# A change to a kernel

A Trainium2 kernel in raw Bass. Each change is traced through the code before it is run; then its result is given, and at the end why.

## The inputs

From the reference program:

~~~python
D_MODEL = 1024
BATCH = 1
SEQ = 256
DEPTH = 1
PLE_DIM = 256
GLA_HEADS = 4
GLA_DK = 64
GLA_DV = 128
GLA_LOWRANK = 16
GLA_TAU = 16.0
GLA_CHUNK = 64
MOBA_HEADS = 4
MOBA_HD = 128
MOBA_BLOCK = 256
MOBA_TOPK = 3
MOBA_QBLOCK = 128
ROPE_THETA = 10000.0
D_FF = 4 * D_MODEL
EPS = 1e-6
GLA_QK_W = GLA_HEADS * GLA_DK
GLA_V_W = GLA_HEADS * GLA_DV
MOBA_W = MOBA_HEADS * MOBA_HD
MIX_W = GLA_V_W + MOBA_W
SPLIT_SIZES = (GLA_QK_W, GLA_QK_W, GLA_V_W, GLA_V_W, GLA_LOWRANK, MOBA_W, MOBA_W, MOBA_W)
IN_W = 2 * GLA_QK_W + 2 * GLA_V_W + GLA_LOWRANK + 3 * MOBA_W
kernel_name = "hymba_gla_moba_sqrelu_ple"
_drawn_inputs = setup_inputs
def setup_inputs(seed: int = 0) -> dict:
    key = jax.random.key(seed)
    ks = jax.random.split(key, 20)
    f32 = jnp.float32
    def nrm(k, shape, scale):
        return jax.random.normal(k, shape, f32) * scale
    def gain(k, shape):
        return 1.0 + 0.02 * jax.random.normal(k, shape, f32)
    L = DEPTH
    return {
        "x": nrm(ks[0], (BATCH, SEQ, D_MODEL), 1.0),
        "p": nrm(ks[1], (DEPTH, BATCH, SEQ, PLE_DIM), 1.0),
        "positions": jnp.broadcast_to(jnp.arange(SEQ, dtype=jnp.int32), (BATCH, SEQ)),
        "g_mix": gain(ks[2], (L, D_MODEL)),
        "w_in": nrm(ks[3], (L, D_MODEL, IN_W), D_MODEL ** -0.5),
        "w_gla_a2": nrm(ks[4], (L, GLA_LOWRANK, GLA_QK_W), GLA_LOWRANK ** -0.5),
        "b_gla_a": nrm(ks[5], (L, GLA_QK_W), 0.1),
        "g_gla_out": gain(ks[6], (L, GLA_DV)),
        "g_moba_q": gain(ks[7], (L, MOBA_HD)),
        "g_moba_k": gain(ks[8], (L, MOBA_HD)),
        "w_out": nrm(ks[9], (L, MIX_W, D_MODEL), MIX_W ** -0.5),
        "g_ffn": gain(ks[10], (L, D_MODEL)),
        "w_up": nrm(ks[11], (L, D_MODEL, D_FF), D_MODEL ** -0.5),
        "w_down": nrm(ks[12], (L, D_FF, D_MODEL), D_FF ** -0.5),
        "g_ple_gate": gain(ks[13], (L, D_MODEL)),
        "w_ple_gate": nrm(ks[14], (L, D_MODEL, D_MODEL), D_MODEL ** -0.5),
        "w_ple_proj": nrm(ks[15], (L, PLE_DIM, D_MODEL), PLE_DIM ** -0.5),
        "g_ple_emb": gain(ks[16], (L, D_MODEL)),
    }
def setup_inputs(seed=0):
    import zlib
    import numpy as np
    out = dict(_drawn_inputs(seed))
    spreads = {}
    factors = {'g_mix': 2.678,
     'b_gla_a': 3.147,
     'g_gla_out': 6.624,
     'g_moba_q': 8.0,
     'g_moba_k': 8.0,
     'g_ffn': 10.222,
     'g_ple_gate': 193.156,
     'g_ple_emb': 200.0}
    for name, (base, spread) in spreads.items():
        noise = np.random.default_rng([zlib.crc32(name.encode()), seed]).standard_normal(out[name].shape)
        drawn = base * np.exp(spread * noise) if base else spread * noise
        out[name] = __import__('jax').numpy.asarray(drawn.astype(out[name].dtype))
    for name, factor in factors.items():
        out[name] = (out[name] * factor).astype(out[name].dtype)
    return out
~~~

## The kernel

This version passes the check below. Parts that the changes do not touch are left out, as marked.

~~~python
import concourse.bass as bass
from concourse import mybir
from contextlib import ExitStack
F32 = mybir.dt.float32
F32R = mybir.dt.float32r
BF16 = mybir.dt.bfloat16
I32 = mybir.dt.int32
ACT = mybir.ActivationFunctionType
ALU = mybir.AluOpType
AXIS_X = mybir.AxisListType.X
P = 128
SEQ, D, D_FF, PLE = 256, 1024, 4096, 256
T = SEQ // P
KT = D // P
NW = 512
GROUPS = D_FF // NW
HEADS = 4
HD = 128
DK, DV = 64, 128
CHUNK = 64
LOWRANK = 16
TAU = 16.0
EPS = 1e-6
WARM_UP = 9
HALF = 1024
RAW, PAIRS = 8, 4
C_GQK, C_GV, C_GG, C_GA, C_MQ, C_MK, C_MV = 0, 512, 1024, 1536, 1552, 2064, 2576
GROUP_COLS = [C_MQ, C_MK, C_GQK, C_GG, C_GV, C_MV]
Z_MQ, Z_MK, Z_GQK, Z_GG, Z_GV, Z_MV = range(6)
H_PP = 4 * 5
H_GROUP = [0, 4, 8, 12, 16, H_PP + 2]
H_OUT = H_GROUP[5] + 4
H_UP0 = H_OUT + KT
H_LOOP = H_UP0 + 4
LOOP_HALVES = 8
H_DOWN_LAST = H_LOOP + LOOP_HALVES * (GROUPS - 1)
H_GATE = H_DOWN_LAST + 4
H_END = H_GATE + 8
TWO_PI = 6.283185307179586
PI_A = 6.28125
PI_B = 0.0019340515136719
PI_C = TWO_PI - PI_A - PI_B
ROUND = 12582912.0
HALF_PI = 1.5707963267948966
PI_BELOW = 3.1415925
MASKED = -1e30
T_BANK = [4, 4, 0]
def build(nc, x, p, positions, g_mix, w_in, w_a2, b_a, g_gla, g_mq, g_mk, w_out, g_ffn, w_up, w_down,
          g_gate, w_gate, w_pp, g_ple, inv_freq, out):
    ctx = ExitStack()
    with ctx:
        def sb(name, shape, dt=F32):
            return ctx.enter_context(nc.sbuf_tensor(name, shape, dt))
        def sem(name):
            return ctx.enter_context(nc.semaphore(name))
# ... lines 56 to 122 left out
        ps = ctx.enter_context(nc.psum_tensor("ps", [P, 8, NW], F32))
# ... lines 124 to 143 left out
        gains_T, gains_ready = sem("gains_T"), sem("gains_ready")
        x_T, act_hi_ready, act_lo_ready = sem("x_T"), sem("act_hi_ready"), sem("act_lo_ready")
        p_T, p_hi_ready, p_lo_ready = sem("p_T"), sem("p_hi_ready"), sem("p_lo_ready")
        ss_ready, ms_ready, rough_ready, rs_ready = sem("ss_ready"), sem("ms_ready"), sem("rough_ready"), sem("rs_ready")
# ... lines 148 to 166 left out
        h_ready, cols_done, last_half = sem("h_ready"), sem("cols_done"), sem("last_half")
        relu_done, squared, hidT_done, hid_hi, hid_lo = (
            sem("relu_done"), sem("squared"), sem("hidT_done"), sem("hid_hi"), sem("hid_lo"))
        gate_done, out_ready, stored = sem("gate_done"), sem("out_ready"), sem("stored")
        dve_chain, act_chain, pool_chain = sem("dve_chain"), sem("act_chain"), sem("pool_chain")
        def cols_half(w, k0, n0):
            return w[k0 * P:(k0 + 2) * P, bass.ds(n0, NW)].rearrange("(k p) n -> p k n", p=P)
        def rows_half(w, r0):
            return w[bass.ds(r0, P), :].rearrange("(k p) n -> p k n", p=P)
        def raw_slot(v, k):
            return w_raw[:, v % RAW, :].rearrange("p (k n) -> p k n", k=k)
        def halfmat(buf, v, k):
            return buf[:, v % PAIRS, :].rearrange("p (k n) -> p k n", k=k)
        block = ctx.enter_context(nc.Block())
        @block.sync
        def _(sp):
            def load(v, src):
                if v >= RAW:
                    sp.wait_ge(lo_done, v - RAW + 1)
                nc.sync.dma_start(raw_slot(v, src.shape[1]), src).then_inc(raw_ready[v % RAW], 16)
# ... lines 187 to 218 left out
            for j in range(4):
                load(H_UP0 + j, cols_half(w_up, 2 * j, 0))
            with sp.Fori(1, GROUPS) as g:
                for j in range(LOOP_HALVES):
                    v = H_LOOP + j
                    sp.wait_ge(lo_done, LOOP_HALVES * g + (v - RAW + 1 - LOOP_HALVES))
                    src = cols_half(w_up, 2 * j, g * NW) if j < 4 else rows_half(w_down, g * NW + ((j - 4) * P - NW))
                    nc.sync.dma_start(raw_slot(v, src.shape[1]), src).then_inc(raw_ready[v % RAW], 16)
            for j in range(4):
                load(H_DOWN_LAST + j, rows_half(w_down, (GROUPS - 1) * NW + j * P))
            for n in range(2):
                for j in range(4):
# ... lines 231 to 238 left out
        def _(act):
            def split(v):
                if v >= PAIRS:
                    act.wait_ge(half_used, v - PAIRS + 1)
                act.wait_ge(raw_ready[v % RAW], 16 * (v // RAW + 1))
                nc.scalar.activation(w_hi[:, v % PAIRS, :], w_raw[:, v % RAW, :], ACT.Copy).then_inc(hi_done, 1)
            links = [0]
            def link(ins):
                links[0] += 1
                ins.then_inc(act_chain, 1)
                act.wait_ge(act_chain, links[0])
            def rough_rsqrt(dst, src, s):
                link(nc.scalar.activation(dst, src, ACT.Ln))
                nc.scalar.activation(dst, dst, ACT.Exp, scale=-0.5).then_inc(s, 1)
            def group_out(i):
                act.wait_ge(half_used, H_GROUP[i] + 4)
                if i == 0:
                    act.wait_ge(rs_ready, 1)
                for t in range(T):
                    last = nc.scalar.activation(z[:, i, t, :], ps[:, 2 * (i % 2) + t, :], ACT.Copy, scale=rs[:, t:t + 1])
                last.then_inc(z_ready, 1)
            def high_transposed(i, b):
                act.wait_ge(x_T, 4 * i + b + 1)
                for k in range(2):
                    c = KT * i + 2 * b + k
                    last = nc.scalar.activation(act_hi[:, 2 * b + k, :], ps[:, T_BANK[i] + b, k * SEQ:(k + 1) * SEQ], ACT.Copy,
                                                scale=gains[:, c:c + 1])
                last.then_inc(act_hi_ready, 1)
            nc.scalar.dma_start(mix_rows[:, :], g_mix.rearrange("(k p) -> k p", p=P)).then_inc(mix_in, 16)
            nc.scalar.preload_act_table(ACT.Sin)
            act.wait_ge(gains_ready, 1)
            high_transposed(0, 0)
            split(0)
            high_transposed(0, 1)
            split(1)
            high_transposed(0, 2)
            high_transposed(0, 3)
            split(2)
            act.wait_ge(ga_in, 16)
            act.wait_ge(ga_zeros, 1)
            nc.scalar.activation(ga_pack[:, :, 0:LOWRANK], w_ga[:, :, :], ACT.Copy).then_inc(ga_hi_ready, 1)
            split(3)
            for t in range(T):
                nc.scalar.activation(scratch[:, t * D:(t + 1) * D], h[:, t, :], ACT.Square,
                                     accum_out=ss[:, t:t + 1]).then_inc(ss_ready, 1)
            act.wait_ge(ga_done, 1)
            nc.scalar.activation(ga_T[:, :], ps[0:2 * LOWRANK, 4, 0:SEQ], ACT.Copy).then_inc(ga_copied, 1)
            act.wait_ge(trig_arg, 1)
            nc.scalar.activation(sin_t[:, :], angle[:, :], ACT.Sin).then_inc(trig_ready, 1)
            nc.scalar.activation(cos_t[:, :], turns[:, :], ACT.Sin).then_inc(trig_ready, 1)
            nc.scalar.preload_act_table_set("natural_log_exp_and_others")
            act.wait_ge(ms_ready, 1)
            rough_rsqrt(rs[:, 0:T], ms[:, 0:T], rough_ready)
            act.wait_ge(p_T, 1)
            nc.scalar.activation(p_hi[:, :, :], ps[:, 2, :].rearrange("p (k s) -> p k s", k=2), ACT.Copy).then_inc(p_hi_ready, 1)
            split(4)
            split(5)
            act.wait_ge(neg_abs_ready, 1)
            act.wait_ge(ones_ready, 1)
            link(nc.scalar.activation(la_nabs[:, :, :], la_nabs[:, :, :], ACT.Exp))
            nc.scalar.activation(la_nabs[:, :, :], la_nabs[:, :, :], ACT.Ln, bias=one[:, 0:1]).then_inc(log1p_ready, 1)
            split(6)
            split(7)
            group_out(0)
            act.wait_ge(z_ready, 1)
            nc.scalar.activation(squares, z[:, Z_MQ, :, :].rearrange("p t n -> p (t n)"), ACT.Square).then_inc(sq_ready, 1)
            split(8)
            split(9)
            act.wait_ge(cums_done, 1)
            nc.scalar.activation(dec[:, :, :, :].rearrange("p t b n -> p t (b n)"), ps[:, 6:8, :], ACT.Exp).then_inc(decays_ready, 1)
            nc.scalar.activation(inv_dec[:, :, :], ps[:, 6:8, 0:256], ACT.Exp, scale=-1.0).then_inc(decays_ready, 1)
            nc.scalar.activation(decay[:, :, :, :].rearrange("p a t c -> p (a t c)"), ps[:, 4, 0:8], ACT.Exp).then_inc(decays_ready, 1)
            act.wait_ge(msq_ready, 1)
            rough_rsqrt(rs_q[:, :], ss_q[:, :], rough_qk)
            split(10)
            split(11)
            group_out(1)
            act.wait_ge(z_ready, 2)
            act.wait_ge(msq_ready, 1)
            nc.scalar.activation(squares, z[:, Z_MK, :, :].rearrange("p t n -> p (t n)"), ACT.Square).then_inc(sq_ready, 1)
            split(12)
            act.wait_ge(qkT_done, 1)
            nc.scalar.activation(q_T.rearrange("p (a h) s -> p a (h s)", a=2), ps[:, 4:6, :], ACT.Copy).then_inc(qkT_copied, 1)
            split(13)
            act.wait_ge(msq_ready, 2)
            rough_rsqrt(rs_k[:, :], ss_k[:, :], rough_qk)
# ... lines 325 to 338 left out
            def softmax_exp(i):
                act.wait_ge(bias_ready, i + 1)
                for hd in (2 * i, 2 * i + 1):
                    for t in range(T):
                        c = 2 * hd + t
                        s = slice(0, P) if t == 0 else slice(P, 3 * P)
                        nc.scalar.activation(probs[:, hd, s], probs[:, hd, s], ACT.Exp, scale=rs_q[:, c:c + 1],
                                             bias=nbias[:, c:c + 1], accum_out=rowsum[:, c:c + 1]).then_inc(exp_done, 1)
# ... lines 347 to 380 left out
            for b in range(2):
                nc.scalar.activation(mix_hi[:, 4 + 2 * b:6 + 2 * b, :], ps[:, 6 + b, :].rearrange("p (k s) -> p k s", k=2),
                                     ACT.Copy).then_inc(mix_hi_ready, 1)
            split(31)
            act.wait_ge(pp1_copied, 1)
            act.wait_ge(gla_gate, T)
            for t in range(T):
                nc.scalar.activation(scratch[:, t * D:(t + 1) * D], e[:, t, :], ACT.Square,
                                     accum_out=ss[:, 6 + t:7 + t]).then_inc(ss_ready, 1)
            act.wait_ge(ms_ready, 2)
            rough_rsqrt(rs[:, 6:8], ms[:, 6:8], rough_ready)
            split(32)
            split(33)
            def residual(i, v):
                for v4 in range(v, v + 3):
                    split(v4)
                for b in range(4):
                    high_transposed(i, b)
                split(v + 3)
                for t in range(T):
                    nc.scalar.activation(scratch[:, t * D:(t + 1) * D], h[:, t, :], ACT.Square,
                                         accum_out=ss[:, 2 * i + t:2 * i + t + 1]).then_inc(ss_ready, 1)
                act.wait_ge(ms_ready, i + 2)
                rough_rsqrt(rs[:, 2 * i:2 * i + T], ms[:, 2 * i:2 * i + T], rough_ready)
            def relu_out(need, bank=0):
                act.wait_ge(half_used, need)
                for t in range(T):
                    nc.scalar.activation(hidden[:, t, :], ps[:, bank + t, :], ACT.Relu, scale=rs[:, 2 + t:3 + t]).then_inc(relu_done, 1)
            residual(1, H_UP0)
            act.wait_ge(rs_ready, 3)
            relu_out(H_LOOP, bank=2)
            with act.Fori(1, GROUPS) as g:
                for j in range(LOOP_HALVES):
                    v = H_LOOP + j
                    act.wait_ge(half_used, LOOP_HALVES * g + (v - PAIRS + 1 - LOOP_HALVES))
                    act.wait_ge(raw_ready[v % RAW], 16 * g + 16 * (v // RAW))
                    nc.scalar.activation(w_hi[:, v % PAIRS, :], w_raw[:, v % RAW, :], ACT.Copy).then_inc(hi_done, 1)
                    if j == 3:
                        for b in range(2):
                            act.wait_ge(hidT_done, 2 * g + (b - 1))
                            nc.scalar.activation(mix_hi[:, 2 * b:2 * b + 2, :], ps[:, 2 + b, :].rearrange("p (k s) -> p k s", k=2),
                                                 ACT.Copy).then_inc(hid_hi, 1)
                relu_out(LOOP_HALVES * g + (H_LOOP + 4 - LOOP_HALVES))
            split(H_DOWN_LAST)
            split(H_DOWN_LAST + 1)
            for b in range(2):
                act.wait_ge(hidT_done, 2 * GROUPS + b - 1)
                nc.scalar.activation(mix_hi[:, 4 + 2 * b:6 + 2 * b, :], ps[:, 2 + b, :].rearrange("p (k s) -> p k s", k=2),
                                     ACT.Copy).then_inc(hid_hi, 1)
            split(H_DOWN_LAST + 2)
            split(H_DOWN_LAST + 3)
            residual(2, H_GATE)
            for v in range(H_GATE + 4, H_END):
                split(v)
            nc.scalar.preload_act_table(ACT.Sigmoid)
            act.wait_ge(rs_ready, 4)
            for n in range(2):
                if n == 0:
                    act.wait_ge(half_used, H_GATE + 4)
                for t in range(T):
                    if n == 1:
                        act.wait_ge(last_half, t + 1)
                    nc.scalar.activation(gate_tmp[:, n, t, :], ps[:, 4 + 2 * n + t, :], ACT.Sigmoid,
                                         scale=rs[:, 4 + t:5 + t]).then_inc(gate_done, 1)
        @block.vector
        def _(dve):
            links = [0]
            def link(ins):
                links[0] += 1
                ins.then_inc(dve_chain, 1)
                dve.wait_ge(dve_chain, links[0])
            def split(v):
                dve.wait_ge(hi_done, v + 1)
                nc.vector.tensor_tensor(w_lo[:, v % PAIRS, :], w_raw[:, v % RAW, :], w_hi[:, v % PAIRS, :].bitcast(F32),
                                        ALU.subtract).then_inc(lo_done, 1)
            def refine(y, m, tmp):
                link(nc.vector.tensor_tensor(tmp, y, y, ALU.mult))
                link(nc.vector.tensor_tensor(tmp, tmp, m, ALU.mult))
                link(nc.vector.tensor_scalar(tmp, tmp, -0.5, 1.5, ALU.mult, ALU.add))
                return nc.vector.tensor_tensor(y, y, tmp, ALU.mult)
            def mean_eps(dst, src, width, s):
                nc.vector.tensor_scalar(dst, src, 1.0 / width, EPS, ALU.mult, ALU.add).then_inc(s, 1)
# ... lines 463 to 468 left out
            def low_transposed(i, b):
                dve.wait_ge(act_hi_ready, 4 * i + b + 1)
                for k in range(2):
                    c = KT * i + 2 * b + k
                    last = nc.vector.scalar_tensor_tensor(
                        act_lo[:, 2 * b + k, :], ps[:, T_BANK[i] + b, k * SEQ:(k + 1) * SEQ], gains[:, c:c + 1],
                        act_hi[:, 2 * b + k, :].bitcast(F32), ALU.mult, ALU.subtract)
                last.then_inc(act_lo_ready, 1)
            low_transposed(0, 0)
            split(0)
            low_transposed(0, 1)
            split(1)
            low_transposed(0, 2)
            split(2)
            low_transposed(0, 3)
            dve.wait_ge(ga_hi_ready, 1)
            nc.vector.tensor_tensor(ga_pack[:, :, LOWRANK:2 * LOWRANK], w_ga[:, :, :], ga_pack[:, :, 0:LOWRANK].bitcast(F32),
                                    ALU.subtract).then_inc(ga_lo_ready, 1)
            split(3)
            dve.wait_ge(pos_in, 16 * T)
            dve.wait_ge(inv_in, 16)
            link(nc.vector.tensor_copy(pos_f[:, :], pos_i[:, :]))
            for t in range(T):
                last = nc.vector.tensor_scalar(angle[:, t * 64:(t + 1) * 64], inv_b[:, :], pos_f[:, t:t + 1], None, ALU.mult)
            link(last)
            link(nc.vector.tensor_scalar(turns[:, :], angle[:, :], 1.0 / TWO_PI, ROUND, ALU.mult, ALU.add))
            link(nc.vector.tensor_scalar(turns[:, :], turns[:, :], -ROUND, None, ALU.add))
            for part in (PI_A, PI_B, PI_C):
                link(nc.vector.scalar_tensor_tensor(angle[:, :], turns[:, :], -part, angle[:, :], ALU.mult, ALU.add))
            link(nc.vector.tensor_scalar(angle[:, :], angle[:, :], PI_BELOW, -PI_BELOW, ALU.min, ALU.max))
            link(nc.vector.scalar_tensor_tensor(turns[:, :], angle[:, :], -1.0, angle[:, :], ALU.mult, ALU.min))
            nc.vector.tensor_scalar(turns[:, :], turns[:, :], HALF_PI, None, ALU.add).then_inc(trig_arg, 1)
            dve.wait_ge(ss_ready, T)
            mean_eps(ms[:, 0:T], ss[:, 0:T], D, ms_ready)
            dve.wait_ge(p_hi_ready, 1)
            nc.vector.tensor_tensor(p_lo[:, :, :], ps[:, 2, :].rearrange("p (k s) -> p k s", k=2), p_hi[:, :, :].bitcast(F32),
                                    ALU.subtract).then_inc(p_lo_ready, 1)
            dve.wait_ge(rough_ready, 1)
            refine(rs[:, 0:T], ms[:, 0:T], nt[:, 0:T]).then_inc(rs_ready, 1)
            dve.wait_ge(gains_T, 2)
            nc.vector.tensor_copy(gains[:, KT:3 * KT], ps[:, 3, KT:3 * KT]).then_inc(gains_ready, 1)
            split(4)
            split(5)
            dve.wait_ge(rs_ready, 1)
            dve.wait_ge(apre_done, 1)
            dve.wait_ge(b_in, 16)
            for t in range(T):
                last = nc.vector.scalar_tensor_tensor(la[:, t, :], ps[:, 5, t * 256:(t + 1) * 256], rs[:, t:t + 1], b_a_b[:, :],
                                                      ALU.mult, ALU.add)
            link(last)
            nc.vector.scalar_tensor_tensor(la_nabs[:, :, :], la[:, :, :], -1.0, la[:, :, :], ALU.mult, ALU.min).then_inc(neg_abs_ready, 1)
            dve.wait_ge(log1p_ready, 1)
            nc.vector.scalar_tensor_tensor(la[:, :, :], la[:, :, :], 0.0, la_nabs[:, :, :], ALU.min, ALU.subtract).then_inc(la_ready, 1)
            split(6)
            split(7)
            def mean_square(i, ssd):
                dve.wait_ge(sq_ready, i + 1)
                link(nc.vector.tensor_reduce(ssd[:, :].rearrange("p (h t) -> p t h", h=HEADS),
                                             squares.rearrange("p (t h d) -> p t h d", t=T, h=HEADS), AXIS_X, ALU.add))
                mean_eps(ssd[:, :], ssd[:, :], HD, msq_ready)
            def rope_low(i, tab):
                zz = z[:, Z_MQ + i, :, :].rearrange("p t (h d) -> p t h d", h=HEADS)
                x1, x2 = zz[:, :, :, 0:64], zz[:, :, :, 64:128]
                if i:
                    dve.wait_ge(qk_ready, 2 * i)
                bc = lambda j: tab[:, j, :, :].unsqueeze(2).broadcast_to([P, T, HEADS, 64])
                nc.vector.tensor_tensor(rope_tmp[:, 0], x1, bc(0), ALU.mult)
                link(nc.vector.tensor_tensor(rope_tmp[:, 1], x2, bc(1), ALU.mult))
                dve.wait_ge(rope_high, 2 * (i + 1))
                nc.vector.tensor_tensor(x1, rope_tmp[:, 0], rope_tmp[:, 1], ALU.subtract).then_inc(qk_ready, 1)
                nc.vector.tensor_tensor(x2, rope_tmp[:, 2], rope_tmp[:, 3], ALU.add).then_inc(qk_ready, 1)
            mean_square(0, ss_q)
# ... lines 541 to 571 left out
            def mask_scores(hd):
                dve.wait_ge(scores_done, hd + 1)
                b = 4 + (hd + 2) % 4
                for t in range(T):
                    lo_c, hi_c = (0, P) if t == 0 else (P, 3 * P)
                    nc.vector.tensor_tensor_reduce(
                        out=probs[:, hd, lo_c:hi_c], in0=ps[:, b, lo_c:hi_c], in1=causal[:, P if t == 0 else 0:2 * P],
                        scale=1.0, scalar=-3e38, op0=ALU.add, op1=ALU.max,
                        accum_out=qmax[:, 2 * hd + t:2 * hd + t + 1]).then_inc(masked, 1)
            def softmax_bias(i):
                c = slice(4 * i, 4 * i + 4)
                dve.wait_ge(masked, 4 * (i + 1))
                nc.vector.scalar_tensor_tensor(nbias[:, c], qmax[:, c], -1.0, rs_q[:, c], ALU.mult, ALU.mult).then_inc(bias_ready, 1)
            def normalise(i):
                c = slice(4 * i, 4 * i + 4)
                dve.wait_ge(exp_done, 4 * (i + 1))
                link(nc.vector.reciprocal(rinv[:, c], rowsum[:, c]))
                for hd in (2 * i, 2 * i + 1):
                    for t in range(T):
                        lo_c, hi_c = (0, P) if t == 0 else (P, 3 * P)
                        last = nc.vector.tensor_scalar(probs[:, hd, lo_c:hi_c], probs[:, hd, lo_c:hi_c],
                                                       rinv[:, 2 * hd + t:2 * hd + t + 1], None, ALU.mult)
                last.then_inc(probs_ready, 1)
# ... lines 595 to 615 left out
            link(nc.vector.tensor_copy(state[:, 0, :, :], ps[:, 6, 0:256].rearrange("p (a v) -> p a v", a=2)))
            for n, bank, c0 in ((1, 7, 0), (2, 6, 256)):
                for a in range(2):
                    last = nc.vector.scalar_tensor_tensor(
                        state[:, n, a, :], state[:, n - 1, a, :], decay[:, a, n // 2, n % 2:n % 2 + 1],
                        ps[:, bank, c0 + a * DV:c0 + (a + 1) * DV], ALU.mult, ALU.add)
                if n == 1:
                    link(last)
# ... lines 624 to 646 left out
            def mix_low(b):
                dve.wait_ge(mix_hi_ready, b + 1)
                nc.vector.tensor_tensor(mix_lo[:, 2 * b:2 * b + 2, :], ps[:, 4 + b, :].rearrange("p (k s) -> p k s", k=2),
                                        mix_hi[:, 2 * b:2 * b + 2, :].bitcast(F32), ALU.subtract).then_inc(mix_lo_ready, 1)
# ... lines 651 to 663 left out
            dve.wait_ge(rs_ready, 2)
            dve.wait_ge(ple_in, 16)
            for t in range(T):
                last = nc.vector.scalar_tensor_tensor(e[:, t, :], e[:, t, :], rs[:, 6 + t:7 + t], g_ple_b[:, :], ALU.mult, ALU.mult)
            last.then_inc(e_ready, 1)
            split(33)
            def residual(i, v, bank):
                split(v)
                split(v + 1)
                for n in range(2):
                    for t in range(T):
                        if (n, t) == (1, T - 1):
                            dve.wait_ge(half_used, v)
                        else:
                            dve.wait_ge(cols_done, 3 * (i - 1) + 2 * n + t + 1)
                        nc.vector.tensor_tensor(h[:, t, n * NW:(n + 1) * NW], ps[:, bank(t, n), :],
                                                h[:, t, n * NW:(n + 1) * NW], ALU.add).then_inc(h_ready, 1)
                for b in range(4):
                    low_transposed(i, b)
                    if b == 1:
                        split(v + 2)
                split(v + 3)
                dve.wait_ge(ss_ready, T * (i + 2))
                mean_eps(ms[:, 2 * i:2 * i + T], ss[:, 2 * i:2 * i + T], D, ms_ready)
                dve.wait_ge(rough_ready, i + 2)
                refine(rs[:, 2 * i:2 * i + T], ms[:, 2 * i:2 * i + T], nt[:, 2 * i:2 * i + T]).then_inc(rs_ready, 1)
            residual(1, H_UP0, lambda t, n: 2 * t + n)
            def square(t, wait):
                dve.wait_ge(relu_done, wait)
                nc.vector.tensor_tensor(hidden[:, t, :], hidden[:, t, :], hidden[:, t, :], ALU.mult).then_inc(squared, 1)
            for t in range(T):
                square(t, t + 1)
            with dve.Fori(1, GROUPS) as g:
                for j in range(LOOP_HALVES):
                    v = H_LOOP + j
                    dve.wait_ge(hi_done, LOOP_HALVES * g + (v + 1 - LOOP_HALVES))
                    nc.vector.tensor_tensor(w_lo[:, v % PAIRS, :], w_raw[:, v % RAW, :], w_hi[:, v % PAIRS, :].bitcast(F32),
                                            ALU.subtract).then_inc(lo_done, 1)
                    if j == 3:
                        for b in range(2):
                            dve.wait_ge(hid_hi, 2 * g + (b - 1))
                            nc.vector.tensor_tensor(mix_lo[:, 2 * b:2 * b + 2, :], ps[:, 2 + b, :].rearrange("p (k s) -> p k s", k=2),
                                                    mix_hi[:, 2 * b:2 * b + 2, :].bitcast(F32), ALU.subtract).then_inc(hid_lo, 1)
                for t in range(T):
                    square(t, T * g + (t + 1))
            split(H_DOWN_LAST)
            split(H_DOWN_LAST + 1)
            for b in range(2):
                dve.wait_ge(hid_hi, 2 * GROUPS + b - 1)
                nc.vector.tensor_tensor(mix_lo[:, 4 + 2 * b:6 + 2 * b, :], ps[:, 2 + b, :].rearrange("p (k s) -> p k s", k=2),
                                        mix_hi[:, 4 + 2 * b:6 + 2 * b, :].bitcast(F32), ALU.subtract).then_inc(hid_lo, 1)
            split(H_DOWN_LAST + 2)
            split(H_DOWN_LAST + 3)
            residual(2, H_GATE, lambda t, n: 4 + 2 * t + n)
            for v in range(H_GATE + 4, H_END):
                split(v)
            dve.wait_ge(e_ready, 1)
            for i in range(4):
                n, t = i // 2, i % 2
                dve.wait_ge(gate_done, i + 1)
                gt = gate_tmp[:, n, t, :]
                link(nc.vector.tensor_tensor(gt, gt, e[:, t, n * NW:(n + 1) * NW], ALU.mult))
                nc.vector.tensor_tensor(gt, gt, h[:, t, n * NW:(n + 1) * NW], ALU.add).then_inc(out_ready, 1)
        @block.gpsimd
        def _(pool):
            links = [0]
            def link(ins):
                links[0] += 1
                ins.then_inc(pool_chain, 1)
                pool.wait_ge(pool_chain, links[0])
            link(nc.gpsimd.memset(ident[:, :], 0.0))
            nc.gpsimd.affine_select(out=ident[:, :], in_=ident[:, :], compare_op=ALU.not_equal, fill=1.0, base=0,
                                    pattern=[[-1, P]], channel_multiplier=1).then_inc(ident_ready, 1)
            nc.gpsimd.memset(tri[:, :], 1.0 / TAU).then_inc(pool_chain, 1)
            nc.gpsimd.memset(chunk_sum[:, :], 0.0).then_inc(pool_chain, 1)
            nc.gpsimd.memset(causal[:, :], 0.0).then_inc(pool_chain, 1)
# ... lines 740 to 768 left out
                nc.gpsimd.tensor_tensor(rope_tmp[:, 2], zz[:, :, :, 64:128], bc(2), ALU.mult).then_inc(rope_high, 1)
                nc.gpsimd.tensor_tensor(rope_tmp[:, 3], zz[:, :, :, 0:64], bc(3), ALU.mult).then_inc(rope_high, 1)
            pool.wait_ge(gg_sig, 1)
            gg = z[:, Z_GG, :, :].rearrange("p t n -> p (t n)")
            link(nc.gpsimd.tensor_tensor(gg, gg, silu_nabs, ALU.mult))
            for t in range(T):
                g3 = z[:, Z_GG, t, :].rearrange("p (h v) -> p h v", h=HEADS)
                nc.gpsimd.tensor_tensor(g3, g3, g_gla_b[:, :].unsqueeze(1).broadcast_to([P, HEADS, DV]), ALU.mult).then_inc(gla_gate, 1)
        @block.tensor
        def _(pe):
            def product(v, hi, lo, k0, kn, bank, first, last, cols, before_t1=None):
                wh, wl = halfmat(w_hi, v, kn), halfmat(w_lo, v, kn)
                by_column = last and cols > NW
                for k, ns in [(k, [n]) for n in range(cols // NW) for k in range(kn)] if by_column else \
                        [(k, list(range(cols // NW))) for k in range(kn)]:
                    for t in range(T):
                        if before_t1 and k == 0 and t == 1:
                            pe.wait_ge(*before_t1)
                        sh = hi[:, k0 + k, t * P:(t + 1) * P]
                        sl = lo[:, k0 + k, t * P:(t + 1) * P]
                        for n in ns:
                            w = slice(n * NW, (n + 1) * NW)
                            nc.tensor.matmul(ps[:, bank(t, n), :], sh, wh[:, k, w], start=first and k == 0, stop=False)
                            nc.tensor.matmul(ps[:, bank(t, n), :], sh, wl[:, k, w], start=False, stop=False)
                        for n in ns:
                            w = slice(n * NW, (n + 1) * NW)
                            mm = nc.tensor.matmul(ps[:, bank(t, n), :], sl, wh[:, k, w], start=False, stop=last and k == kn - 1)
                        if by_column and (ns[0], t) != (1, T - 1):
                            mm.then_inc(cols_done, 1)
                mm.then_inc(half_used, 1)
            def first_product(v, i, bank):
                wh, wl = halfmat(w_hi, v, 2), halfmat(w_lo, v, 2)
                for a, w, start in ((act_hi, wh, True), (act_lo, wh, False), (act_hi, wl, False)):
                    if a is act_lo:
                        pe.wait_ge(act_lo_ready, 4 * i + 1)
                    elif w is wl:
                        pe.wait_ge(lo_done, v + 1)
                    else:
                        pe.wait_ge(act_hi_ready, 4 * i + 1)
                        pe.wait_ge(hi_done, v + 1)
                    for k in range(2):
                        for t in range(T):
                            mm = nc.tensor.matmul(ps[:, bank + t, :], a[:, k, t * P:(t + 1) * P], w[:, k, :],
                                                  start=start and k == 0, stop=False)
                mm.then_inc(half_used, 1)
            def transposes(i, b):
                for k in range(2):
                    for t in range(T):
                        c = (k * T + t) * P
                        kt = 2 * b + k
                        mm = nc.tensor.transpose(ps[:, T_BANK[i] + b, c:c + P], h[:, t, kt * P:(kt + 1) * P], ident[:, :])
                mm.then_inc(x_T, 1)
            pe.wait_ge(zeros_ready, 1)
            for _ in range(WARM_UP):
                nc.tensor.matmul(ps[:, 7, :], zeros[:, 0:P], zeros[:, :], start=True, stop=True)
            pe.wait_ge(mix_in, 16)
            pe.wait_ge(ident_ready, 1)
            nc.tensor.transpose(ps[:, 3, 0:KT], mix_rows[:, :], ident[0:KT, 0:KT]).then_inc(gains_T, 1)
            for t in range(T):
                pe.wait_ge(x_in[t], 16)
            for b in range(4):
                transposes(0, b)
            def w_in_half(v):
                i = max(g for g in range(6) if H_GROUP[g] <= v)
                j = v - H_GROUP[i]
                if j == 0 and i >= 2:
                    pe.wait_ge(z_ready, i - 1)
                if j == 0 and i == 1:
                    pe.wait_ge(p_lo_ready, 1)
                    pe.wait_ge(gains_ready, 2)
                if j == 0 and i == 5:
                    pe.wait_ge(pp0_copied, 1)
                if i == 0:
                    pe.wait_ge(act_lo_ready, j + 1)
                pe.wait_ge(lo_done, v + 1)
                product(v, act_hi, act_lo, 2 * j, 2, lambda t, n: 2 * (i % 2) + t, j == 0, j == 3, NW)
            first_product(0, 0, 0)
            w_in_half(1)
            w_in_half(2)
            pe.wait_ge(act_lo_ready, 4)
            pe.wait_ge(ga_lo_ready, 1)
            for k in range(KT):
                nc.tensor.matmul(ps[:, 4, 0:SEQ], ga_pack[:, k, :], act_hi[:, k, :], start=k == 0, stop=False)
                mm = nc.tensor.matmul(ps[:, 4, 0:SEQ], ga_pack[:, k, :], act_lo[:, k, :], start=False, stop=k == KT - 1)
            mm.then_inc(ga_done, 1)
            pe.wait_ge(p_in, 16 * T)
            for k in range(2):
                for t in range(T):
                    mm = nc.tensor.transpose(ps[:, 2, (k * T + t) * P:(k * T + t + 1) * P], p_sb[:, t, k * P:(k + 1) * P], ident[:, :])
            mm.then_inc(p_T, 1)
            pe.wait_ge(rows_in, 16 * 2)
            nc.tensor.transpose(ps[:, 3, KT:3 * KT], gain_rows[:, :], ident[0:2 * KT, 0:2 * KT]).then_inc(gains_T, 1)
            w_in_half(3)
            pe.wait_ge(ga_copied, 1)
            pe.wait_ge(a2_in, 16 * 2)
            for t in range(T):
                mm = nc.tensor.matmul(ps[:, 5, t * 256:(t + 1) * 256], ga_T[:, t * P:(t + 1) * P], a2[:, :], start=True, stop=True)
            mm.then_inc(apre_done, 1)
            for v in (4, 5):
                w_in_half(v)
            pe.wait_ge(la_ready, 1)
            pe.wait_ge(consts, 1)
            for t in range(T):
                nc.tensor.matmul(ps[:, 6 + t, 0:256], tri[:, :], la[:, t, :], start=True, stop=True)
                nc.tensor.matmul(ps[:, 6 + t, 256:512], rest[:, :], la[:, t, :], start=True, stop=True)
            for a in range(2):
                for t in range(T):
                    mm = nc.tensor.matmul(ps[:, 4, 4 * a + 2 * t:4 * a + 2 * t + 2], la[:, t, a * P:(a + 1) * P], chunk_sum[:, :],
                                          start=True, stop=True)
            mm.then_inc(cums_done, 1)
            for v in range(6, 9):
                w_in_half(v)
            def head_transposes(i, bank):
                for hd in range(HEADS):
                    for t in range(T):
                        c = ((hd % 2) * T + t) * P
                        mm = nc.tensor.transpose(ps[:, bank + hd // 2, c:c + P], z[:, Z_MQ + i, t, hd * HD:(hd + 1) * HD], ident[:, :])
                mm.then_inc(qkT_done, 1)
            pe.wait_ge(qk_ready, 2)
            pe.wait_ge(decays_ready, 3)
            head_transposes(0, 4)
            for v in range(9, 13):
                w_in_half(v)
            pe.wait_ge(qk_ready, 6)
            head_transposes(1, 6)
            w_in_half(13)
            w_in_half(14)
            pe.wait_ge(gla_ops, 2)
            pe.wait_ge(qkT_copied, 1)
# ... lines 898 to 902 left out
            mm.then_inc(glaT_done, 1)
            w_in_half(15)
            def scores(hd):
                b = 4 + (hd + 2) % 4
                nc.tensor.matmul(ps[:, b, 0:P], q_T[:, hd, 0:P], k_T[:, hd, 0:P], start=True, stop=True)
                nc.tensor.matmul(ps[:, b, P:3 * P], q_T[:, hd, P:2 * P], k_T[:, hd, :], start=True, stop=True).then_inc(scores_done, 1)
            pe.wait_ge(qkT_copied, 2)
            scores(0)
            scores(1)
            w_in_half(16)
            pe.wait_ge(glaT_copied, 2)
            scores(2)
            scores(3)
            w_in_half(17)
            pe.wait_ge(masked, 4)
            for par in range(2):
# ... lines 919 to 923 left out
                mm.then_inc(aT_done, 1)
            w_in_half(18)
            w_in_half(19)
            def pp_half(n):
                pe.wait_ge(z_ready, 4 + n)
                pe.wait_ge(lo_done, H_PP + n + 1)
                product(H_PP + n, p_hi, p_lo, 0, 2, lambda t, _: 2 * (1 - n) + t, True, True, NW)
# ... lines 931 to 934 left out
            for n in range(3):
                t, r = n // 2, slice((n % 2) * CHUNK, (n % 2 + 1) * CHUNK)
                bank, c0 = (7, 0) if n == 1 else (6, 256 * (n // 2))
                for hd in range(HEADS):
                    a, par = hd // 2, hd % 2
                    mm = nc.tensor.matmul(ps[par * DK:(par + 1) * DK, bank, c0 + a * DV:c0 + (a + 1) * DV],
                                          dec[r, t, 1, hd * DK:(hd + 1) * DK], z[r, Z_GV, t, hd * DV:(hd + 1) * DV],
                                          start=True, stop=True)
# ... lines 943 to 946 left out
            for par in range(2):
                r = slice(par * DK, (par + 1) * DK)
                for t in range(T):
                    for a in range(2):
# ... lines 951 to 954 left out
                        for m in range(2):
                            n = 2 * t + m
                            if n:
                                mm = nc.tensor.matmul(ps[m * CHUNK:(m + 1) * CHUNK, 4 + par, c:c + DV],
                                                      qd_T[r, a, t, m * CHUNK:(m + 1) * CHUNK], state[r, n - 1, a, :],
                                                      start=False, stop=True, skip_group_check=True)
            mm.then_inc(o_done, 1)
            w_in_half(22)
            def prob_transposes(i):
                pe.wait_ge(probs_ready, i + 1)
                for hd in (2 * i, 2 * i + 1):
                    for m in range(3):
                        mm = nc.tensor.transpose(ps[:, 6 + hd % 2, m * P:(m + 1) * P], probs[:, hd, m * P:(m + 1) * P], ident[:, :])
                mm.then_inc(pT_done, 1)
            prob_transposes(0)
            w_in_half(23)
            pe.wait_ge(pT_copied, 1)
            prob_transposes(1)
            w_in_half(24)
            pe.wait_ge(o_ready, 2)
            for hd in range(HEADS):
# ... lines 976 to 978 left out
            mm.then_inc(oT_done, 1)
            w_in_half(25)
            pe.wait_ge(pp1_copied, 1)
            def w_out_half(j, before_t1=None):
                if j in (0, 4):
                    pe.wait_ge(mix_lo_ready, 2 if j == 0 else 4)
                pe.wait_ge(lo_done, H_OUT + j + 1)
                product(H_OUT + j, mix_hi, mix_lo, j, 1, lambda t, n: 2 * t + n, j == 0, j == KT - 1, D, before_t1)
            w_out_half(0, (z_ready, 6))
            pe.wait_ge(pT_copied, 2)
            for hd in range(HEADS):
# ... lines 990 to 992 left out
                mm = nc.tensor.matmul(ps[:, 6 + hd // 2, c + P:c + SEQ], z[:, Z_MV, 1, d], probs_T[:, hd, SEQ:SEQ + P],
                                      start=False, stop=True, skip_group_check=True)
            mm.then_inc(pv_done, 1)
            for j in range(1, KT):
                w_out_half(j)
            def residual_transposes(i):
                for n in range(2):
                    for t in range(T):
                        pe.wait_ge(h_ready, 4 * (i - 1) + 2 * n + t + 1)
                        for b in (2 * n, 2 * n + 1):
                            for k in range(2):
                                kt, c = 2 * b + k, (k * T + t) * P
                                mm = nc.tensor.transpose(ps[:, T_BANK[i] + b, c:c + P], h[:, t, kt * P:(kt + 1) * P], ident[:, :])
                            if t == T - 1:
                                mm.then_inc(x_T, 1)
            residual_transposes(1)
            first_product(H_UP0, 1, 2)
            for j in range(1, 4):
                pe.wait_ge(act_lo_ready, 4 + j + 1)
                pe.wait_ge(lo_done, H_UP0 + j + 1)
                product(H_UP0 + j, act_hi, act_lo, 2 * j, 2, lambda t, n: 2 + t, False, j == 3, NW)
            def hidden_transposes(g):
                for t in range(T):
                    pe.wait_ge(squared, T * g + (t + 1 - T))
                    for b in range(2):
                        for k in range(2):
                            kt = 2 * b + k
                            mm = nc.tensor.transpose(ps[:, 2 + b, (k * T + t) * P:(k * T + t + 1) * P],
                                                     hidden[:, t, kt * P:(kt + 1) * P], ident[:, :])
                        if t == T - 1:
                            mm.then_inc(hidT_done, 1)
            def down(g, v0, lo_wait, k0=0, first=False, last=False, between=None):
                for j in range(4):
                    if j % 2 == 0:
                        pe.wait_ge(hid_lo, 2 * g - 1 + j // 2)
                    if j == 2 and between:
                        between()
                    pe.wait_ge(lo_done, lo_wait + j)
                    product(v0 + j, mix_hi, mix_lo, k0 + j, 1, lambda t, n: 4 + 2 * t + n, first and j == 0, last and j == 3, D)
            def ffn_group(g, **how):
                for j in range(4):
                    if j == (1 if how.get("first") else 0):
                        hidden_transposes(g)
                    pe.wait_ge(lo_done, LOOP_HALVES * g + (H_LOOP + j + 1 - LOOP_HALVES))
                    product(H_LOOP + j, act_hi, act_lo, 2 * j, 2, lambda t, n: t, j == 0, j == 3, NW)
                down(g, H_LOOP + 4, LOOP_HALVES * g + (H_LOOP + 5 - LOOP_HALVES), **how)
            ffn_group(1, first=True)
            with pe.Fori(2, GROUPS - 1) as g:
                ffn_group(g)
            ffn_group(GROUPS - 1, between=lambda: hidden_transposes(GROUPS))
            down(GROUPS, H_DOWN_LAST, H_DOWN_LAST + 1, k0=4, last=True)
            residual_transposes(2)
            for n in range(2):
                for j in range(4):
                    v = H_GATE + 4 * n + j
                    if v == H_GATE:
                        first_product(v, 2, 4)
                        continue
                    if n == 0:
                        pe.wait_ge(act_lo_ready, 8 + j + 1)
                    pe.wait_ge(lo_done, v + 1)
                    if v < H_END - 1:
                        product(v, act_hi, act_lo, 2 * j, 2, lambda t, _: 4 + 2 * n + t, j == 0, j == 3, NW)
            wh, wl = halfmat(w_hi, v, 2), halfmat(w_lo, v, 2)
            for t in range(T):
                o = ps[:, 6 + t, :]
                for k in range(2):
                    sh, sl = (a[:, KT - 2 + k, t * P:(t + 1) * P] for a in (act_hi, act_lo))
                    nc.tensor.matmul(o, sh, wh[:, k, :], start=False, stop=False)
                    nc.tensor.matmul(o, sh, wl[:, k, :], start=False, stop=False)
                    mm = nc.tensor.matmul(o, sl, wh[:, k, :], start=False, stop=k == 1)
                mm.then_inc(last_half, 1)
_INS = ["x", "p", "positions", "g_mix", "w_in", "w_gla_a2", "b_gla_a", "g_gla_out", "g_moba_q", "g_moba_k", "w_out",
        "g_ffn", "w_up", "w_down", "g_ple_gate", "w_ple_gate", "w_ple_proj", "g_ple_emb"]
def kernel(**inputs):
    import numpy as np
    import concourse.bacc as bacc
    from concourse.bass_utils import run_bass_kernel_spmd
    nc = bacc.Bacc("TRN2", target_bir_lowering=False, num_devices=1)
    arrays, args = {}, []
    def add(name, a):
        arrays[name] = a
        args.append(nc.dram_tensor(name, a.shape, mybir.dt.from_np(a.dtype), kind="ExternalInput").ap())
    for name in _INS:
        a = np.ascontiguousarray(inputs[name])
        while a.ndim > 1 and a.shape[0] == 1:
            a = a[0]
        add("in_" + name, a)
    half = HD // 2
    add("inv_freq", (np.float32(1.0) / np.float32(10000.0) ** (np.arange(half, dtype=np.float32) / np.float32(half))).astype(np.float32))
    args.append(nc.dram_tensor("out", (SEQ, D), F32, kind="ExternalOutput").ap())
# ... lines 1084 to 1087 left out
~~~

## The check

Each version is built for the chip and then run in the instruction-level simulator with its race detector on. The run must end, and the outputs must be finite and agree with the reference within bounds. A version can fail by a data race, a semaphore race, a deadlock, NaN or inf, wrong values, a read of memory that it has not written, or a refusal by the build. The simulator fills memory that was never written with NaN and refuses most reads of bytes that still belong to an earlier tile. The race detector takes semaphore waits and drains, with what follows from them, as order. Queue order serves between TensorE's matmuls and transposes, except in the row-tile case below; on another engine it does not order a compute instruction's write after an earlier compute instruction's read, whatever the distance. It also counts as data races, when nothing orders them, two engines on one PSUM bank and 32-partition quadrant, reads included; two matmuls from different row tiles of one tiling mode into one bank and quadrant; and two Pool instructions in which different Q7 cores both read or both write the same 16 partitions, the cores being counted from each operand's start partition. A wait on an engine's compute instruction covers its earlier compute instructions. Most reads of SBUF or PSUM bytes last written under another tensor's name are refused, padding included.

## Change 1, to the kernel above

~~~diff
--- before.py
+++ after.py
@@ -283,6 +283,7 @@
                                      accum_out=ss[:, t:t + 1]).then_inc(ss_ready, 1)
             act.wait_ge(ga_done, 1)
             nc.scalar.activation(ga_T[:, :], ps[0:2 * LOWRANK, 4, 0:SEQ], ACT.Copy).then_inc(ga_copied, 1)
+            split(4)
             act.wait_ge(trig_arg, 1)
             nc.scalar.activation(sin_t[:, :], angle[:, :], ACT.Sin).then_inc(trig_ready, 1)
             nc.scalar.activation(cos_t[:, :], turns[:, :], ACT.Sin).then_inc(trig_ready, 1)
@@ -291,7 +292,6 @@
             rough_rsqrt(rs[:, 0:T], ms[:, 0:T], rough_ready)
             act.wait_ge(p_T, 1)
             nc.scalar.activation(p_hi[:, :, :], ps[:, 2, :].rearrange("p (k s) -> p k s", k=2), ACT.Copy).then_inc(p_hi_ready, 1)
-            split(4)
             split(5)
             act.wait_ge(neg_abs_ready, 1)
             act.wait_ge(ones_ready, 1)
@@ -408,19 +408,23 @@
                     nc.scalar.activation(hidden[:, t, :], ps[:, bank + t, :], ACT.Relu, scale=rs[:, 2 + t:3 + t]).then_inc(relu_done, 1)
             residual(1, H_UP0)
             act.wait_ge(rs_ready, 3)
-            relu_out(H_LOOP, bank=2)
-            with act.Fori(1, GROUPS) as g:
+            def ffn_group(g):
                 for j in range(LOOP_HALVES):
                     v = H_LOOP + j
                     act.wait_ge(half_used, LOOP_HALVES * g + (v - PAIRS + 1 - LOOP_HALVES))
                     act.wait_ge(raw_ready[v % RAW], 16 * g + 16 * (v // RAW))
                     nc.scalar.activation(w_hi[:, v % PAIRS, :], w_raw[:, v % RAW, :], ACT.Copy).then_inc(hi_done, 1)
+                    if j == 2 and isinstance(g, int):
+                        relu_out(H_LOOP, bank=2)
                     if j == 3:
                         for b in range(2):
                             act.wait_ge(hidT_done, 2 * g + (b - 1))
                             nc.scalar.activation(mix_hi[:, 2 * b:2 * b + 2, :], ps[:, 2 + b, :].rearrange("p (k s) -> p k s", k=2),
                                                  ACT.Copy).then_inc(hid_hi, 1)
                 relu_out(LOOP_HALVES * g + (H_LOOP + 4 - LOOP_HALVES))
+            ffn_group(1)
+            with act.Fori(2, GROUPS) as g:
+                ffn_group(g)
             split(H_DOWN_LAST)
             split(H_DOWN_LAST + 1)
             for b in range(2):
@@ -500,6 +504,7 @@
             nc.vector.tensor_scalar(turns[:, :], turns[:, :], HALF_PI, None, ALU.add).then_inc(trig_arg, 1)
             dve.wait_ge(ss_ready, T)
             mean_eps(ms[:, 0:T], ss[:, 0:T], D, ms_ready)
+            split(4)
             dve.wait_ge(p_hi_ready, 1)
             nc.vector.tensor_tensor(p_lo[:, :, :], ps[:, 2, :].rearrange("p (k s) -> p k s", k=2), p_hi[:, :, :].bitcast(F32),
                                     ALU.subtract).then_inc(p_lo_ready, 1)
@@ -507,7 +512,6 @@
             refine(rs[:, 0:T], ms[:, 0:T], nt[:, 0:T]).then_inc(rs_ready, 1)
             dve.wait_ge(gains_T, 2)
             nc.vector.tensor_copy(gains[:, KT:3 * KT], ps[:, 3, KT:3 * KT]).then_inc(gains_ready, 1)
-            split(4)
             split(5)
             dve.wait_ge(rs_ready, 1)
             dve.wait_ge(apre_done, 1)
@@ -691,14 +695,15 @@
             def square(t, wait):
                 dve.wait_ge(relu_done, wait)
                 nc.vector.tensor_tensor(hidden[:, t, :], hidden[:, t, :], hidden[:, t, :], ALU.mult).then_inc(squared, 1)
-            for t in range(T):
-                square(t, t + 1)
-            with dve.Fori(1, GROUPS) as g:
+            def ffn_group(g):
                 for j in range(LOOP_HALVES):
                     v = H_LOOP + j
                     dve.wait_ge(hi_done, LOOP_HALVES * g + (v + 1 - LOOP_HALVES))
                     nc.vector.tensor_tensor(w_lo[:, v % PAIRS, :], w_raw[:, v % RAW, :], w_hi[:, v % PAIRS, :].bitcast(F32),
                                             ALU.subtract).then_inc(lo_done, 1)
+                    if j == 2 and isinstance(g, int):
+                        for t in range(T):
+                            square(t, t + 1)
                     if j == 3:
                         for b in range(2):
                             dve.wait_ge(hid_hi, 2 * g + (b - 1))
@@ -706,6 +711,9 @@
                                                     mix_hi[:, 2 * b:2 * b + 2, :].bitcast(F32), ALU.subtract).then_inc(hid_lo, 1)
                 for t in range(T):
                     square(t, T * g + (t + 1))
+            ffn_group(1)
+            with dve.Fori(2, GROUPS) as g:
+                ffn_group(g)
             split(H_DOWN_LAST)
             split(H_DOWN_LAST + 1)
             for b in range(2):
@@ -796,20 +804,20 @@
                         if by_column and (ns[0], t) != (1, T - 1):
                             mm.then_inc(cols_done, 1)
                 mm.then_inc(half_used, 1)
-            def first_product(v, i, bank):
+            def first_product(v, i, bank, j=0):
                 wh, wl = halfmat(w_hi, v, 2), halfmat(w_lo, v, 2)
                 for a, w, start in ((act_hi, wh, True), (act_lo, wh, False), (act_hi, wl, False)):
                     if a is act_lo:
-                        pe.wait_ge(act_lo_ready, 4 * i + 1)
+                        pe.wait_ge(act_lo_ready, 4 * i + j + 1)
                     elif w is wl:
                         pe.wait_ge(lo_done, v + 1)
                     else:
-                        pe.wait_ge(act_hi_ready, 4 * i + 1)
+                        pe.wait_ge(act_hi_ready, 4 * i + j + 1)
                         pe.wait_ge(hi_done, v + 1)
                     for k in range(2):
                         for t in range(T):
-                            mm = nc.tensor.matmul(ps[:, bank + t, :], a[:, k, t * P:(t + 1) * P], w[:, k, :],
-                                                  start=start and k == 0, stop=False)
+                            mm = nc.tensor.matmul(ps[:, bank + t, :], a[:, 2 * j + k, t * P:(t + 1) * P], w[:, k, :],
+                                                  start=start and j == 0 and k == 0, stop=False)
                 mm.then_inc(half_used, 1)
             def transposes(i, b):
                 for k in range(2):
@@ -843,7 +851,7 @@
                 pe.wait_ge(lo_done, v + 1)
                 product(v, act_hi, act_lo, 2 * j, 2, lambda t, n: 2 * (i % 2) + t, j == 0, j == 3, NW)
             first_product(0, 0, 0)
-            w_in_half(1)
+            first_product(1, 0, 0, j=1)
             w_in_half(2)
             pe.wait_ge(act_lo_ready, 4)
             pe.wait_ge(ga_lo_ready, 1)
@@ -1032,6 +1040,8 @@
             def ffn_group(g, **how):
                 for j in range(4):
                     if j == (1 if how.get("first") else 0):
+                        if j:
+                            pe.wait_ge(relu_done, T)
                         hidden_transposes(g)
                     pe.wait_ge(lo_done, LOOP_HALVES * g + (H_LOOP + j + 1 - LOOP_HALVES))
                     product(H_LOOP + j, act_hi, act_lo, 2 * j, 2, lambda t, n: t, j == 0, j == 3, NW)
~~~

### Trace

1. The hunks in diff order.
   - ACT: `split(4)` moves from after the `p_hi` copy to before the `trig_arg` wait (w_hi slot 0, w_raw slot 4, `half_used`, `raw_ready[4]`, `hi_done`).
   - ACT: group 1 leaves the Fori. `relu_out(H_LOOP, bank=2)` moves behind its third split (banks 2 and 3, `hidden`, `relu_done`). The loop becomes `Fori(2, GROUPS)`.
   - DVE: `split(4)` moves before the `p_hi_ready` wait (w_lo slot 0, `lo_done`).
   - DVE: group 1 is peeled likewise, with the first two squares behind its third split (`hidden`, `squared`).
   - PE: `first_product` gains `j`, and half 1 uses it (act_hi/act_lo 2 and 3, banks 0 and 1, `half_used`).
   - PE: `pe.wait_ge(relu_done, T)` is added before the first hidden transposes.

2. Constants. H_PP = 20, H_GROUP[5] = 22, H_OUT = 26, H_UP0 = 34, H_LOOP = 38, GROUPS = 8, H_DOWN_LAST = 94.

3. ACT `split(4)`. It waits `half_used >= 1` and `raw_ready[4] >= 16`, then writes w_hi slot 0, last read by PE in half 0. `first_product(0, 0, 0)` puts its increment on its last matmul, and matmuls complete in program order, so the slot is free. Loads below v = 8 take no `lo_done` wait. The SP lines around load 4 are left out, so any other wait there is not judged.

4. Can the earlier `split(4)` close a cycle? ACT reaches it after `ga_done >= 1`. PE needs halves 0 to 2, `act_lo_ready` 4 and `ga_lo_ready` for that, and DVE issues all of them before its trigonometry. DVE then increments `trig_arg`, waits `ss_ready >= 2` (ACT squares issued before `ga_done`), increments `ms_ready`, and waits `hi_done >= 5`. ACT gives that fifth increment without any DVE result later than `ga_lo_ready`. Then ACT takes `trig_arg`, `ms_ready` and `p_T`, and increments `p_hi_ready`. No cycle.

5. DVE `split(4)` writes w_lo slot 0. `hi_done >= 5` includes ACT's wait on `half_used >= 1`, and first_product's third pass, the reader of wl, precedes that increment. Load 12 waits `lo_done >= 5`, which now comes sooner, but slot 4's two readers (ACT, then DVE) are still both covered.

6. What did `lo_done >= 5` formerly imply for PE half 4? It implied the DVE reads of bank 2 (`p_lo`) and bank 3 (`gains`). Half 4 writes those banks with start. `w_in_half(4)` has i = 1, j = 0, so it runs `pe.wait_ge(p_lo_ready, 1)` and `pe.wait_ge(gains_ready, 2)`. The first includes ACT's `p_hi` read through `p_hi_ready`; the second covers the gains copy. Both banks are closed without `lo_done`. Half 5 still waits `lo_done >= 6`, and that split stays after the gains copy.

7. `first_product(1, 0, 0, j=1)`. The waits are `act_hi_ready >= 2`, `hi_done >= 2`, `act_lo_ready >= 2`, `lo_done >= 2`. ACT's order is transposed 0, split 0, transposed 1, split 1; DVE's is the same. Indices 2*1 + k = 2, 3 match `product(v, ..., 2 * j, 2, ...)`. Is the start flag safe? `start and j == 0 and k == 0` is False for half 1, so the bits of half 0 stay and it adds. Banks 0 and 1 are bank + t, as `2 * (i % 2) + t` gives for i = 0. All three terms hi·hi, lo·hi, hi·lo are present. The half_used increment remains last, after every read of w_hi and w_lo. The calls for halves 34 and 86 onward use j = 0 and keep waits 4i + 1 and the old start.

8. ACT group 1. For v = 38, 39, 40 the half_used waits are 8 + v - 3 - 8 = 35, 36, 37; then relu waits 38; then v = 41 waits 38. The raw waits are 16 + 16*(38//8) = 80 for slot 6, 80 for slot 7, and 16 + 80 = 96 for slot 0, agreeing with `16 * (v // RAW + 1)`. PE finishes halves 34 to 37 with `lo_done` up to 38, which DVE gives in `residual(1)`. All these waits can be met.

9. Does DVE block? It waits `hi_done` 39, 40, 41, then `relu_done` 1 and 2. ACT issues relu after `hi_done` 41 and `half_used` 38, with no later DVE result needed. PE needs `lo_done >= 39` for half 38, then `relu_done >= 2`, `squared >= 1` and 2. These follow. ACT's split 41, then `hidT_done` 1 and 2, follow PE's transposes; DVE's `hid_hi` 1 and 2 follow ACT. No cycle.

10. Banks 2 and 3. Formerly the split of half 38 stood behind the relu on ACT. Now PE can run half 38 while relu reads banks 2 and 3. Half 38 writes `lambda t, n: t`, banks 0 and 1, so no conflict. Then `hidden_transposes(1)` for t = 0 writes bank 3 after `squared >= 1`, which proves only relu t = 0; relu t = 1 reads bank 3. The collision would be real without the added `pe.wait_ge(relu_done, T)`: j = 1 with first=True is truthy, so 2 is awaited and both reads are finished.

11. Banks 0 and 1 at half 38: DVE's residual reads are covered by PE's `h_ready` waits up to 4 in `residual_transposes(1)`. Banks 4 to 7 in down: `act_lo_ready` 8 was waited on in half 37.

12. `hidden`. relu writes it, `square` waits `relu_done` t + 1 and rewrites it, PE reads after `squared`. Group 1's closing relu waits `half_used >= 42`, that is half 41, behind the transposes. Its squares wait `relu_done` 3 and 4. `rs[:, 2:4]` is still guarded by `rs_ready >= 3`, kept before the group.

13. Slots in the peeled group. w_lo for v = 38 to 41 is protected through `hi_done`, as before. The mix_hi writes at j = 3 follow `half_used >= 38`, past the w_out reads. The mix_lo writes follow `hid_hi`.

14. Loops. `ffn_group(1)` plus g = 2 to 7 gives seven groups, as SP's `Fori(1, GROUPS)` and PE's 1, 2 to 6, 7. At g = 2 the half_used wait for v = 38 is 43; at g = 7 v = 45 waits 42 + 48 = 90 with final half 93. `isinstance(g, int)` holds only for the literal 1; if a loop variable counted as an int, the relu would repeat, but loop variables enter addresses such as `bass.ds` as run-time values, so that is unlikely. The final `relu_done` total is 2 + 14 = 16, and `hidden_transposes(8)` waits `squared` 16.

15. Table use: the Copy of `split(4)` runs with the Sin set active; the Trainium skill (ScalarE: Activation LUTs) puts copy in every set. Relu is filler in each set too.

16. Weighing. No fault stands. The riskiest new overlap is bank 3 between relu t = 1 and the hidden transposes, closed by `pe.wait_ge(relu_done, T)`. The second is banks 2 and 3 at half 4, closed by `p_lo_ready` and `gains_ready`. The forecast is a pass, with some doubt left for the omitted SP lines.

Verdict before the run: it passes the check (chance of passing: 91 in 100).

### Result

The version passed the check.

## Why change 1 passed

A near version failed with a data race:

~~~text
PsumBankConflict: PSUM bank conflict (core 0): PE WRITE(ps) and the earlier Activation READ(ps) both use PSUM bank 3, partitions 0-31, and nothing orders them: the earlier instruction is Activation instruction #125 and engine PE is only synchronized with Activation instructions through #124.
Prior Instruction I-515 : ACT Activation out=[dt.float32@z_set+512:[[6144, 128], [1, 512]]] in=[dt.float32@ps_set+1536:[[4096, 128], [1, 512]], 0, dt.float32@rs_set+3:[[8, 128], [1, 1]], 0] func=ActivationFunctionType.Relu  update:S[relu_done]++1
[cut]
~~~

From that version to this one:

~~~diff
--- before.py
+++ after.py
@@ -1041,4 +1041,6 @@
                 for j in range(4):
                     if j == (1 if how.get("first") else 0):
+                        if j:
+                            pe.wait_ge(relu_done, T)
                         hidden_transposes(g)
                     pe.wait_ge(lo_done, LOOP_HALVES * g + (H_LOOP + j + 1 - LOOP_HALVES))
~~~

The easiest place to break is PSUM bank 3 at the first hidden transposes. In the earlier passing kernel, `relu_out(H_LOOP, bank=2)` preceded ACT's split of half 38. PE's wait `lo_done >= 39` for that half, through `hi_done`, therefore covered both relu reads. Change 1 puts the relu behind the split of half 40, so that cover is gone.

`hidden_transposes(1)` with t = 0 writes banks 2 and 3 after `squared >= 1`. That count reaches back only to relu t = 0, which read bank 2. `pe.wait_ge(relu_done, T)` adds relu t = 1, which reads bank 3.

The near version differs only in lacking that wait. Its message names the Relu reading `ps_set+1536` (512 * 3, bank 3) with `rs_set+3` (2 + t for t = 1). PE was synchronized through Activation instruction #124, and this read is #125. The PE instruction is cut off; it is likely the t = 0 transpose into bank 3.

The deciding rule, from the check and the PSUM page, is that two engines must not use one bank and quadrant unordered. Half 38 itself is safe, since it writes banks 0 and 1.

On a chip. No chip run of this version is shown, and a pass in the simulator leaves that open.

The trace in hindsight. The forecast was right. Step 10 decided it, and the near version's message shows the collision it predicted without the wait.

Step 7 is false in "halves 34 and 86 onward": H_GATE = 94 + 4 = 98, so the other `first_product` calls are for halves 34 and 98. Both use j = 0, so its conclusion stands.

Steps 3 and 16 left the omitted SP lines open, and step 14 guessed that a loop variable is not an `int`. The pass settles both for the simulator.

To carry over. When a PSUM read on ACT moves behind a split whose semaphore chain used to cover it for PE, check which banks PE writes next and whether its remaining waits cover every read of them; here `squared >= 1` covered only the t = 0 read, while the t = 0 transposes write both banks.
